# A change to a kernel

A Trainium2 kernel in raw Bass. Each change is traced through the code before it is run; then its result is given, and at the end why.

## The inputs

From the reference program:

~~~python
D_MODEL = 1024
BATCH = 1
SEQ = 256
DEPTH = 1
D_MIX = D_MODEL
ATTN_HEADS = 8
ATTN_HD = 64
ATTN_W = ATTN_HEADS * ATTN_HD
MOBA_BLOCK = 256
MOBA_TOPK = 3
Q_BLOCK = 128
REC_HEADS = 4
REC_DK = 128
REC_DV = 128
REC_W = REC_HEADS * REC_DK
REC_VW = REC_HEADS * REC_DV
REC_CHUNK = 64
PEER_HEADS = 8
PEER_NKEYS = 128
PEER_N = PEER_NKEYS * PEER_NKEYS
PEER_DKEY = 256
PEER_TOPK = 16
PEER_TOKEN_BLOCK = 128
NORM_EPS = 1e-6
IN_WIDTHS = [ATTN_W, ATTN_W, ATTN_W, REC_W, REC_W, REC_VW, REC_VW]
IN_COLS = sum(IN_WIDTHS)
IN_SPLITS = [int(c) for c in np.cumsum(IN_WIDTHS)[:-1]]
DEPTH_2 = 2
CHUNK = 64
HEAD_DIM = 64
CONV_WIDTH = D_MODEL // 2
LRU_WIDTH = D_MODEL // 2
CONV_GROUPS = CONV_WIDTH // HEAD_DIM
LRU_HEADS = LRU_WIDTH // HEAD_DIM
SHORT_CONV_K = 3
LRU_CONV_K = 4
RG_C = 8.0
SB_HEADS = D_MODEL // HEAD_DIM
D_FF = ((8 * D_MODEL // 3 + 255) // 256) * 256
N_MOD = 6
EPS = 1e-6
_drawn_inputs = setup_inputs
def setup_inputs(seed=0):
    out = dict(first_inputs(seed))
    for name, value in second_inputs(seed + 1).items():
        if name != "x":
            out[name + "_2"] = value
    return out
def setup_inputs(seed=0):
    import zlib
    import numpy as np
    out = dict(_drawn_inputs(seed))
    spreads = {}
    factors = {'norm2_g': 4.53,
     'l0_mix_norm_2': 5.714,
     'l0_conv_b_b_2': 64.0,
     'l0_rg_a_b_2': 200.0,
     'l0_rg_x_b_2': 200.0,
     'l0_ffn_norm_2': 43.364,
     'l1_mix_norm_2': 200.0,
     'l1_q_norm_2': 200.0,
     'l1_k_norm_2': 200.0,
     'l1_ffn_norm_2': 53.483}
    for name, (base, spread) in spreads.items():
        noise = np.random.default_rng([zlib.crc32(name.encode()), seed]).standard_normal(out[name].shape)
        drawn = base * np.exp(spread * noise) if base else spread * noise
        out[name] = __import__('jax').numpy.asarray(drawn.astype(out[name].dtype))
    for name, factor in factors.items():
        out[name] = (out[name] * factor).astype(out[name].dtype)
    return out
~~~

## The kernel

This version passes the check below. Parts that the changes do not touch are left out, as marked.

~~~python
from contextlib import ExitStack
import numpy as np
import concourse.bass as bass
from concourse import mybir
F32 = mybir.dt.float32
F32R = mybir.dt.float32r
I32 = mybir.dt.int32
U32 = mybir.dt.uint32
ALU = mybir.AluOpType
ACT = mybir.ActivationFunctionType
AX = mybir.AxisListType
P = 128
D = 1024
T = 256
KT = D // P
# ... lines 16 to 19 left out
SLOTS = PH * TOPK
FF = 2816
FU = FF // P
# ... lines 23 to 25 left out
NEG = -1e30
LAYERS = [("inproj", 14), ("outproj", 4), ("peerq", 8), ("l0in", 10), ("l0out", 4),
          ("ffn0", FU), ("qkv", 12), ("l1out", 4), ("ffn1", FU)]
UNIT0, UNITS = {}, {}
_at = 0
for _name, _n in LAYERS:
    UNIT0[_name], UNITS[_name] = _at, _n
# ... lines 33 to 36 left out
ADA_OPS = 64
# ... lines 38 to 55 left out
MCOL_AT = [5 * 512, 6 * 512, 5 * 512]
# ... lines 57 to 68 left out
def build(nc, xT, cols_d, w_d, alibi_d, masks_d, ident_d, tri_d, blk_d, sbmask_d, iota_d, subk_d, rg_d,
          u_d, v_d, out):
    with ExitStack() as ctx:
        def sb(name, shape, dt=F32):
            return ctx.enter_context(nc.sbuf_tensor(name, shape, dt))
# ... lines 74 to 76 left out
        bank = [psum[:, 512 * i:512 * i + 512] for i in range(8)]
# ... lines 78 to 81 left out
        NORM = bank[7]
# ... lines 83 to 86 left out
        hT = sb("hT", [P, KT, T])
        sq = sb("sq", [P, KT, T])
        rstd = sb("rstd", [P, T])
        lnv = sb("lnv", [P, T])
# ... lines 91 to 93 left out
        mcol = sb("mcol", [P, 96])
        gain = sb("gain", [P, 4, 8])
        silc = sb("silc", [P, 8])
        small = sb("small", [P, 64])
        S = {}
# ... lines 99 to 101 left out
        arena = first.enter_context(nc.sbuf_tensor("arena", [P, ARENA], F32))
        def place(base, items, on=arena):
            at, arena = base, on
            for name, shape, *dt in items:
                n = int(np.prod(shape))
                v = arena[:, at:at + n]
                if dt:
                    v = v.bitcast(dt[0])
                if len(shape) == 2:
                    v = v.rearrange("p (a b) -> p a b", b=shape[1])
                elif len(shape) == 3:
                    v = v.rearrange("p (a b c) -> p a b c", b=shape[1], c=shape[2])
                S[name] = v
                at += n
            assert at <= on.shape[1], (at, items[0][0])
            return at
# ... lines 118 to 133 left out
        sq_flat = sq[:, :, :].rearrange("p a b -> p (a b)")
# ... lines 135 to 145 left out
        xh = sb("xh", [P, KT, T])
        second = sb("second", [P, 12544])
        for n, shape in [(f"{n}{i}", [P, 256]) for i in (0, 1) for n in ("fh", "fl")] + \
                        [("yh", [P, KT, T]), ("yl", [P, KT, T])] + \
                        [(f"{n}{i}", [P, 1024]) for i in (0, 1) for n in ("dhi", "dlo")] + [("xl", [P, KT, T])] + \
                        [(f"{n}{i}", [P, 2048]) for i in (0, 1) for n in ("whi", "wlo")]:
# ... lines 152 to 168 stand in the diff
            return ap.bitcast(F32R)
        def col(name, i=0, n=1):
            return cols[:, COL[name][0] + i:COL[name][0] + i + n]
        x_in = sem("x_in")
# ... lines 173 to 176 left out
        unit_done = sem("unit_done")
# ... lines 178 to 181 left out
        norm_sq, norm_sum, norm_rs, norm_out = (sem(n) for n in (
            "norm_sq", "norm_sum", "norm_rs", "norm_out"))
        h_new = sem("h_new")
# ... lines 185 to 198 left out
        silc_ready, ada_mac, mcol_ps, mcol_ready, lam_a, lam_b = (sem(n) for n in (
            "silc_ready", "ada_mac", "mcol_ps", "mcol_ready", "lam_a", "lam_b"))
        ada_in = [sem(f"ada_in{i}") for i in range(ADA_RING)]
        ada_in_late = [sem(f"ada_in_late{i}") for i in range((ADA_OPS - ADA_LATE) // 2)]
# ... lines 203 to 207 left out
        w_hi, w_lo, d_hi, d_lo, x_hi, x_lo, f_full, f_hi, f_lo = (sem(n) for n in (
# ... lines 209 to 213 left out
        class Order:
            def __init__(self, eng, s):
                self.eng, self.s, self.n = eng, s, 0
            def mark(self, ins):
                ins.then_inc(self.s, 1)
                self.n += 1
                return self.n
            def wait(self, n=None):
                self.eng.wait_ge(self.s, self.n if n is None else n)
        H_MIX, H_F, H_L0, H_FFN0, H_L1, H_FINAL = 4, 20, 28, 36, 44, 52
        def wait_unit_out(eng, g, it=0):
            for name, base, per in (("outproj", 0, 1), ("l0out", H_F, 2), ("l1out", H_FFN0, 2)):
                if UNIT0[name] <= g < UNIT0[name] + UNITS[name]:
                    eng.wait_ge(h_new, base + per * (g - UNIT0[name] + 1))
                    return
            for f in (0, 1):
                j = g - UNIT0[f"ffn{f}"]
                if 0 <= j < FU:
                    eng.wait_ge(f_full, it * 4 + (FU * f + j + 1))
# ... lines 233 to 263 left out
        def _(sp):
# ... lines 265 to 267 left out
            def load_ada(upto):
                for i in range(ada_next[0], min(upto, ADA_OPS)):
                    if i == 3:
                        sp.wait_ge(norm_sum, 1)
# ... lines 272 to 279 left out
            def wait_slot(g, it=0):
# ... lines 281 to 283 left out
                if b >= SPLIT0:
                    for f, k in (("ffn0", 0), ("ffn1", 1)):
                        if UNIT0[f] <= b < UNIT0[f] + FU:
                            sp.wait_ge(d_lo, it * 4 + (b - UNIT0[f] + 1 + FU * k))
# ... lines 288 to 292 left out
                sp.wait_ge(unit_done, it * 4 + (b + 1))
            sp.dma_start(cols[:, :], cols_d).then_inc(x_in, 16)
            sp.dma_start(hT[:, :, :], xT).then_inc(x_in, 16)
# ... lines 296 to 305 left out
            sp.wait_ge(unit_done, SPLIT0)
            sp.wait_ge(mcol_ps, 16)
# ... lines 308 to 317 left out
            sp.wait_ge(h_new, H_FINAL)
            sp.dma_start(out, hT[:, :, :]).then_inc(stored, 16)
            sp.wait_ge(stored, 16)
        @block.gpsimd
        def _(pool):
# ... lines 323 to 330 left out
            seq.wait()
            pool.wait_ge(hg_f, 4)
            g.tensor_scalar(flat(S["kk"]), flat(S["fT"]), -1.0, 1.0, ALU.mult, ALU.add).then_inc(hg_kk, 1)
# ... lines 334 to 348 left out
            pool.wait_ge(h_new, H_MIX)
# ... lines 350 to 374 left out
            for i in range(ADA_OPS):
                if i >= ADA2_RING:
                    pool.wait_ge(ada_mac, ADA_OPS + i - ADA2_RING + 1)
                g.dma_start(ada2_slot[i % ADA2_RING].rearrange("p (u c) -> p u c", u=2), ada_weights(1, i)
                            ).then_inc(ada2_in[i % ADA2_RING], 16)
            pool.wait_ge(h_new, H_FFN0)
            pool.wait_ge(mcol_ps, 32)
            g.dma_start(S["tri"], tri_d).then_inc(late_in, 16)
            g.dma_start(S["blk"], blk_d).then_inc(late_in, 16)
            g.dma_start(S["sbmask"], sbmask_d).then_inc(late_in, 16)
            pool.wait_ge(late_in, 64)
            for h in range(SBH):
                pool.wait_ge(z_w, h + 1)
# ... lines 388 to 390 left out
        @block.scalar
        def _(act):
            a = nc.scalar
# ... lines 394 to 419 stand in the diff
                    act.wait_ge(unit_done, it * 4 + (g - 1))
                a.activation(r32(S[f"whi{g % 2}"]), slot(g, 0, 2048), ACT.Copy).then_inc(w_hi, 1)
            def split_down(f, j, it=0):
                g = UNIT0[f"ffn{f}"] + j
                if j >= 2:
                    act.wait_ge(ffn_used, it * 4 + down_done(f, j - 2))
                a.activation(r32(S[f"dhi{j % 2}"]), slot(g, 2048, 3072), ACT.Copy).then_inc(d_hi, 1)
            def read_unit(g, fn, dst, **kw):
                act.wait_ge(unit_done, g + 1)
# ... lines 429 to 432 left out
            a.activation(silc[:, :], col("c", 0, 8), ACT.Silu).then_inc(silc_ready, 1)
# ... lines 434 to 438 left out
            a.activation(small[:, 8:12], small[:, 4:8], ACT.Sigmoid).then_inc(lam_b, 1)
            load_log_exp()
            act.wait_ge(hg_f, 4)
            a.activation(flat(S["lf"]), flat(S["fT"]), ACT.Ln).then_inc(hg_lf, 1)
            def level_exp(i):
                act.wait_ge(hg_d, 2 * i + 2)
                a.activation(flat(S[f"D{i % 2}"]), flat(S[f"D{i % 2}"]), ACT.Exp).then_inc(hg_e, 1)
# ... lines 446 to 476 left out
            for tt in range(TT):
# ... lines 478 to 480 left out
                a.activation(flat(S["osq"]), bank[2 + tt][:, :], ACT.Square).then_inc(rec_ss, 1)
            act.wait_ge(rec_var, 2)
            seq.mark(a.activation(S["osm"][:, 40:48], S["osm"][:, 32:40], ACT.Ln, scale=1.0 / P, bias=col("eps")))
            seq.wait()
            a.activation(S["osm"][:, 48:56], S["osm"][:, 40:48], ACT.Exp, scale=-0.5).then_inc(rec_rs, 1)
            for tt in range(TT):
                act.wait_ge(rec_t, tt + 1)
                for h in range(RH):
                    a.activation(S["cat"][:, 4 + h, tt * P:(tt + 1) * P], bank[4 + tt][:, h * P:(h + 1) * P],
                                 ACT.Copy, scale=col("recg", h)).then_inc(rec_cat, 1)
# ... lines 491 to 506 left out
            seq.wait()
            a.activation(small[:, 28:32], small[:, 24:28], ACT.Ln, bias=col("one")).then_inc(lam_b, 1)
            def gate_exp(gp):
# ... lines 510 to 512 left out
                a.activation(g3, g3, ACT.Exp).then_inc(gate_e, 1)
# ... lines 514 to 517 left out
            def diag(c, n):
# ... lines 519 to 521 left out
                a.activation(S["diag"][:, c % DIAGS, :], ident[:, :], ACT.Copy,
                             scale=S["wts"][:, n // SLOTS, n % SLOTS:n % SLOTS + 1]).then_inc(diag_ready, 1)
# ... lines 524 to 526 left out
            def tail_square(tt):
                for half in range(2):
                    act.wait_ge(t_add, 2 * tt + half + 1)
                    a.activation(sq[:, 4 * half:4 * half + 4, own(tt)], hT[:, 4 * half:4 * half + 4, own(tt)],
                                 ACT.Square).then_inc(t_sq, 1)
            def tail_first(tt):
                act.wait_ge(t_sum, tt + 1)
                seq.mark(a.activation(lnv[:, own(tt)], TAIL[:, own(tt)], ACT.Ln, scale=1.0 / D, bias=col("eps")))
                seq.wait()
                a.activation(lnv[:, own(1 - tt)], lnv[:, own(tt)], ACT.Exp, scale=-1.0).then_inc(t_rr, 1)
                a.activation(rstd[:, own(tt)], lnv[:, own(tt)], ACT.Exp, scale=-0.5).then_inc(t_rr, 1)
            def tail_second(tt):
# ... lines 539 to 541 left out
                seq.wait()
                a.activation(lnv[:, own(1 - tt)], lnv[:, own(tt)], ACT.Exp, scale=-0.5).then_inc(t_r2, 1)
            def tail_high(tt):
                for k in range(KT):
                    act.wait_ge(t_y, 8 * tt + k + 1)
                    if tt == 0 and k == 0:
                        act.wait_ge(unit_done, SPLIT0)
                        act.wait_ge(hn_t, 4)
                    a.activation(r32(xh[:, k, own(tt)]), sq[:, k, own(tt)], ACT.Identity, bias=mcol[:, k:k + 1]
                                 ).then_inc(x_hi, 1)
            gate_exp(0)
            gelu(0)
            for c, n in enumerate(V_PE):
# ... lines 555 to 567 left out
                if n in (190, 196):
                    if n == 190:
                        act.wait_ge(idx_ready, len(BATCH))
                        act.wait_ge(mcol_ps, 16)
# ... lines 572 to 582 left out
            for j in range(2):
                act.wait_ge(unit_done, G0 + j + 1)
# ... lines 585 to 595 left out
            for b in range(8):
                act.wait_ge(rg_ps, b // 2 + 1)
                dst = S["rT"] if b < 4 else S["iT"]
                a.activation(dst[:, b % 4, :], bank[2 + b // 2][:, 256 * (b % 2):256 * (b % 2) + 256], ACT.Sigmoid,
                             bias=col("ba" if b < 4 else "bx", b % 4)).then_inc(rg_sig, 1)
# ... lines 601 to 611 left out
            a.activation(flat(S["l1"]), flat(S["tT"]), ACT.Ln, scale=2.0).then_inc(lru_l, 1)
            a.activation(flat(S["l2"]), flat(S["tT"]), ACT.Ln, bias=col("one")).then_inc(lru_l, 1)
            split(G0 + 9)
            act.wait_ge(lru_d, 1)
            a.activation(flat(S["l1"]), flat(S["l1"]), ACT.Exp, scale=0.5).then_inc(lru_s, 1)
            split(G0 + 10)
            act.wait_ge(cat0_full, 1)
            a.activation(r32(flat(S["cat0h"][:, 4:8, :])), flat(S["hs"]), ACT.Copy).then_inc(cat0_hi, 1)
            wait_unit_out(act, G0 + 8)
# ... lines 621 to 631 stand in the diff
                def hidden(j, u, it):
                    act.wait_ge(unit_done, it * 4 + (G0 + u + 1))
                    if not isinstance(j, int) or j >= 2:
                        act.wait_ge(f_full, it * 4 + (n0 + u - 1))
                    a.activation(S[f"sg{u % 2}"], bank[(G0 + u) % 2][:, 0:256], ACT.Silu).then_inc(ffn_silu, 1)
                    act.wait_ge(f_full, it * 4 + (n0 + u + 1))
                    if not isinstance(j, int) or j >= 2:
                        act.wait_ge(ffn_used, it * 4 + down_done(f, u - 2))
                    a.activation(r32(S[f"fh{u % 2}"]), S[f"fa{u % 2}"], ACT.Copy).then_inc(f_hi, 1)
                def body(j, u, it):
                    hidden(j, u, it)
                    split(G0 + u + 2, it)
                    split_down(f, u + 2, it)
                body(0, 0, 0)
                body(1, 1, 0)
                looped(act, 2, FU - 4, body)
                for j in range(FU - 4, FU):
                    hidden(j, j, 0)
                    if j < FU - 2:
                        split(G0 + j + 2)
                        split_down(f, j + 2)
# ... lines 653 to 659 stand in the diff
                a.activation(S["rsh"][:, i, :], bank[2 + i % 2][:, :], ACT.Ln, scale=1.0 / HD, bias=col("eps")
                             ).then_inc(qk_ln, 1)
            for i in range(8):
                dst = flat((S["qT"] if i < 4 else S["kT"])[:, 2 * (i % 4):2 * (i % 4) + 2, :])
                read_unit(G0 + i, ACT.Copy, dst)
                split(G0 + i + 2)
# ... lines 666 to 668 left out
                a.activation(S["sqh"][:, i % 2, :], dst, ACT.Square).then_inc(qk_sq, 1)
# ... lines 670 to 672 left out
            for c in range(4):
                read_unit(G0 + 8 + c, ACT.Copy, S["vrow"][:, :, 256 * c:256 * c + 256])
                split(G0 + 10 + c)
                for i in (2 * c, 2 * c + 1):
                    act.wait_ge(qk_ln, i + 1)
                    a.activation(S["rsh"][:, i, :], S["rsh"][:, i, :], ACT.Exp, scale=-0.5).then_inc(qk_rs, 1)
            def z_first(h):
# ... lines 680 to 682 left out
                seq.wait()
                seq.mark(a.activation(S[f"ez{b}"], S[f"az{b}"], ACT.Exp, scale=-1.0))
                seq.wait()
                if h >= 2:
                    act.wait_ge(z_sp, h - 1)
                a.activation(S[f"lz{b}"], S[f"ez{b}"], ACT.Ln, bias=col("one")).then_inc(z_ln, 1)
            def z_second(h):
# ... lines 690 to 692 left out
                a.activation(S[f"wz{h % 2}"], S[f"ls{h % 2}"], ACT.Exp).then_inc(z_w, 1)
            def z_copy(pr):
                act.wait_ge(z_o, 2 * pr + 2)
                a.activation(r32(S["oTh"][:, pr, :]), bank[6 + pr % 2][:, 0:256], ACT.Copy).then_inc(z_out, 1)
            for h in range(SBH + 3):
                if h < SBH:
                    z_first(h)
                if 0 <= h - 1 < SBH:
# ... lines 701 to 711 stand in the diff
            v = nc.vector
            seq = Order(dve, dve_seq)
            def norm(n, gains, dst):
                dve.wait_ge(norm_rs, n + 1)
                for k in range(KT):
                    v.scalar_tensor_tensor(dst[:, k, :], hT[:, k, :], gains[:, k:k + 1], rstd[:, :],
# ... lines 718 to 728 stand in the diff
                                ALU.subtract).then_inc(w_lo, 1)
            def split_down(f, j, it=0):
                g, n = UNIT0[f"ffn{f}"] + j, FU * f + j
                dve.wait_ge(d_hi, it * 4 + (n + 1))
                v.tensor_tensor(r32(S[f"dlo{j % 2}"]), slot(g, 2048, 3072), S[f"dhi{j % 2}"],
                                ALU.subtract).then_inc(d_lo, 1)
            ada_next = [0]
            def ada_ops(upto):
                for i in range(ada_next[0], upto):
                    layer, j = i // ADA_OPS, i % ADA_OPS
                    k = j % 8
                    if layer:
                        w, acc = ada2_slot[j % ADA2_RING], ada2_acc[j // 8]
                        dve.wait_ge(ada2_in[j % ADA2_RING], 16 * (j // ADA2_RING + 1))
                    else:
                        (w, landed_ada, count), acc = ada_slot(j), ada_acc[j // 8]
                        dve.wait_ge(landed_ada, count)
                    if i == 0:
                        dve.wait_ge(silc_ready, 1)
                    if k == 0:
                        v.tensor_scalar(acc, w, silc[:, k:k + 1], None, ALU.mult).then_inc(ada_mac, 1)
                    else:
                        dve.wait_ge(ada_mac, i)
                        v.scalar_tensor_tensor(acc, w, silc[:, k:k + 1], acc, ALU.mult, ALU.add).then_inc(ada_mac, 1)
                ada_next[0] = max(ada_next[0], upto)
            def modulation(ps, lo, hi):
                seq.mark(v.tensor_tensor(mcol[:, lo:hi], psum[:, ps:ps + hi - lo], col("adab", lo, hi - lo), ALU.add))
                seq.wait()
                for i, (n, c) in enumerate((("mix0", 8), ("ffng0", 32), ("mix1", 56), ("ffng1", 80))):
                    if lo <= c < hi:
                        seq.mark(v.scalar_tensor_tensor(gain[:, i, :], mcol[:, c:c + 8], 1.0, col(n, 0, 8),
                                                        ALU.add, ALU.mult))
                seq.wait()
            def read_unit(g, dst):
                dve.wait_ge(unit_done, g + 1)
                v.tensor_copy(dst, bank[g % 2][:, :]).then_inc(unit_out[g % 2], 1)
            dve.wait_ge(x_in, 48)
            v.tensor_tensor(small[:, 4:8], col("lb", 0, 4), col("lb", 4, 4), ALU.subtract).then_inc(lam_a, 1)
            v.tensor_scalar(small[:, 16:20], col("lam", 0, 4), -1.0, None, ALU.mult).then_inc(dve_seq, 1)
            seq.n += 1
            seq.wait()
            v.tensor_tensor(small[:, 20:24], small[:, 16:20], col("lam", 0, 4), ALU.max).then_inc(lam_a, 1)
# ... lines 771 to 774 left out
            seq.wait()
            wait_unit_out(dve, 2)
            wait_unit_out(dve, 3)
            for h in range(RH):
                v.tensor_scalar(S["fT"][:, h, :], S["fT"][:, h, :], small[:, 12 + h:13 + h], small[:, 8 + h:9 + h],
                                ALU.mult, ALU.add).then_inc(hg_f, 1)
            seq.mark(v.memset(flat(S["D1"]), 1.0))
            seq.wait()
# ... lines 783 to 788 left out
            def level_diff(i):
# ... lines 790 to 795 left out
                v.tensor_tensor(Dd[:, :, 0, :], ref, cum[:, :, 0, :], ALU.subtract).then_inc(hg_d, 1)
                v.tensor_tensor(Dd[:, :, 1, :], cum[:, :, 1, :], ref, ALU.subtract).then_inc(hg_d, 1)
# ... lines 798 to 809 left out
            def at_logits(i):
# ... lines 811 to 814 left out
                v.tensor_tensor(S[f"L{b}"], bank[4][:, :], S["alibi"][:, i, :], ALU.add).then_inc(at_l, 1)
# ... lines 816 to 821 left out
                seq.wait()
                v.tensor_scalar(m, m, -1.0, None, ALU.mult).then_inc(at_mx, 1)
            def at_norm(i):
# ... lines 825 to 830 left out
                seq.wait()
# ... lines 832 to 834 left out
            def at_store(i):
                dve.wait_ge(at_o, i + 1)
                p0 = 64 * (i % 2)
                if i < 4:
                    c = 2 * (i // 2)
                    v.tensor_copy(S["cat"][p0:p0 + 64, c:c + 2, P:T],
                                  bank[6][p0:p0 + 64, 0:T].rearrange("p (a t) -> p a t", a=2)).then_inc(at_cat, 1)
# ... lines 842 to 846 left out
            for u in range(4, 14):
                if u in (6, 7):
                    read_unit(u, flat(S["ka"][:, 2 * (u - 6):2 * (u - 6) + 2, :]))
                if u in (8, 9, 10, 11):
                    c = u % 2
                    dst = S["va"] if u < 10 else S["irow"]
                    dve.wait_ge(unit_done, u + 1)
# ... lines 854 to 1045 left out
            for n in range(ROWS):
# ... lines 1047 to 1059 left out
                if n == 40:
# ... lines 1061 to 1063 left out
                    seq.wait()
# ... lines 1065 to 1067 left out
                if n == 55:
                    dve.wait_ge(mcol_ps, 16)
                    modulation(MCOL_AT[0], 0, 48)
                    seq.mark(v.tensor_tensor(gg, col("normf", 0, 8), gain[:, 0, :], ALU.mult))
                    v.tensor_tensor(gf2, col("normf", 0, 8), col("normf", 0, 8), ALU.mult).then_inc(mcol_ready, 1)
                    dve.wait_ge(mcol_ready, 1)
# ... lines 1074 to 1105 left out
            for k in range(4):
# ... lines 1107 to 1117 left out
                if k < 3:
                    seq.wait()
                if k in (0, 2):
                    split(G0 + 4 + k // 2)
            def product(j):
                dve.wait_ge(unit_done, G0 + j + 1)
# ... lines 1124 to 1128 left out
            def conv(k):
                if k:
                    seq.wait()
# ... lines 1132 to 1139 left out
            def conv_gate(j):
                dve.wait_ge(unit_done, G0 + j + 1)
# ... lines 1142 to 1144 left out
            def low(half, src, n):
                dve.wait_ge(cat0_hi, n)
                v.tensor_tensor(r32(flat(S["cat0l"][:, 4 * half:4 * half + 4, :])), flat(src),
                                flat(S["cat0h"][:, 4 * half:4 * half + 4, :]), ALU.subtract).then_inc(cat0_ready, 1)
# ... lines 1149 to 1158 left out
            v.tensor_tensor(flat(S["l1"]), flat(S["l1"]), flat(S["l2"]), ALU.subtract).then_inc(lru_d, 1)
# ... lines 1160 to 1165 left out
            for b in range(LH):
                v.tensor_tensor_scan(S["hs"][:, b, :], S["aT"][:, b, :], S["bT"][:, b, :], 0.0,
                                     ALU.mult, ALU.add).then_inc(lru_s, 1)
# ... lines 1169 to 1174 left out
            seq.wait()
            conv_gate(8)
            conv_gate(9)
            low(0, S["cv"], 2)
# ... lines 1179 to 1193 stand in the diff
                    fa, fh, fl = (S[f"{n}{u % 2}"] for n in ("fa", "fh", "fl"))
                    dve.wait_ge(ffn_silu, it * 4 + (FU * f + u + 1))
                    if not isinstance(j, int) or j >= 2:
                        dve.wait_ge(f_lo, it * 4 + (FU * f + u - 1))
                    v.tensor_tensor(fa, S[f"sg{u % 2}"], bank[(G0 + u) % 2][:, 256:512], ALU.mult
                                    ).then_inc(f_full, 1)
                    dve.wait_ge(f_hi, it * 4 + (FU * f + u + 1))
# ... lines 1201 to 1207 stand in the diff
                    split(G0 + u + 2, it)
                    ada_late(3 * u + 2)
                    split_down(f, u + 2, it)
                    ada_late(3 * u + 3)
                body(0, 0, 0)
                body(1, 1, 0)
                if f == 0:
                    for j in range(2, FU - 4):
                        body(j, j, 0)
                else:
                    looped(dve, 2, FU - 4, body)
                for j in range(FU - 4, FU):
                    hidden(j, j, 0)
                    ada_late(3 * j + 3)
# ... lines 1222 to 1229 stand in the diff
                                           mcol[:, m0 + k:m0 + k + 1], hT[:, k, :], ALU.mult, ALU.add
                                           ).then_inc(h_new, 1)
# ... lines 1232 to 1246 stand in the diff
                dst = flat((S["qT"] if i < 4 else S["kT"])[:, 2 * (i % 4):2 * (i % 4) + 2, :])
                dve.wait_ge(qk_rs, i + 1)
                v.scalar_tensor_tensor(dst, dst, small[:, 44:45] if i < 4 else col("kn"), S["rsh"][:, i, :],
# ... lines 1250 to 1255 stand in the diff
                z = bank[2 + b][:, 0:384]
                dve.wait_ge(z_ln, h + 1)
                v.scalar_tensor_tensor(S[f"sp{b}"], z, 0.0, S[f"lz{b}"], ALU.max, ALU.add).then_inc(z_sp, 1)
                dve.wait_ge(z_sp, h + 1)
# ... lines 1260 to 1263 left out
                v.scalar_tensor_tensor(S[f"ls{b}"], z, 1.0, S[f"sp{b}"], ALU.mult, ALU.subtract).then_inc(z_ls, 1)
            def z_second(h):
# ... lines 1266 to 1268 left out
                v.tensor_tensor(S[f"ls{b}"], S[f"ls{b}"], bank[4 + b][:, 0:384], ALU.add).then_inc(z_arg, 1)
            def z_low(pr):
                dve.wait_ge(z_out, pr + 1)
                v.tensor_tensor(r32(S["oTl"][:, pr, :]), bank[6 + pr % 2][:, 0:256], S["oTh"][:, pr, :],
                                ALU.subtract).then_inc(z_lo, 1)
# ... lines 1274 to 1277 left out
                    z_first(h)
                if h >= 4 and h % 2 == 0 and (h - 4) // 2 < 8:
                    z_low((h - 4) // 2)
# ... lines 1281 to 1295 stand in the diff
                    wait_unit_out(pe, g - 2, it)
            def features(g, src, ready=None):
                w = slot(g, 0, 2048).rearrange("p (b k c) -> p b k c", b=2, k=KT)
                for b in range(2):
                    for k in range(KT):
                        if ready is not None and b == 0:
                            pe.wait_ge(ready[0], ready[1] + k + 1)
                        ins = t.matmul(bank[g % 2][:, b * T:(b + 1) * T], w[:, b, k, :], src[:, k, :],
                                       start=(k == 0), stop=(k == KT - 1))
                ins.then_inc(unit_done, 1)
            def rows(g, src):
                w = slot(g, 0, 2048).rearrange("p (b k c) -> p b k c", b=2, k=KT)
                for tt in range(TT):
                    for k in range(KT):
                        ins = t.matmul(bank[g % 2][:, tt * 256:tt * 256 + 256].rearrange("p (b c) -> p b c", b=2),
                                       src[:, k, tt * P:(tt + 1) * P], w[:, :, k, :],
                                       start=(k == 0), stop=(k == KT - 1))
                ins.then_inc(unit_done, 1)
            THREE = ((0, 0), (0, 1), (1, 0))
            def split_features(g, hi, lo, ready=None):
# ... lines 1316 to 1329 stand in the diff
                wait_unit_out(pe, g - 2)
                w = [S[f"{n}{g % 2}"].rearrange("p (b k c) -> p b k c", b=2, k=KT) for n in ("whi", "wlo")]
                for tt in range(TT):
                    for k in range(KT):
                        for i, j in THREE:
                            ins = t.matmul(bank[g % 2][:, tt * 256:tt * 256 + 256].rearrange("p (b c) -> p b c", b=2),
                                           r32((hi, lo)[j][:, k, tt * P:(tt + 1) * P]), r32(w[i][:, :, k, :]),
                                           start=(k == 0 and i + j == 0), stop=(k == KT - 1 and i == 1))
                ins.then_inc(unit_done, 1)
# ... lines 1339 to 1450 left out
            def scores(b):
                tt, h, n = BATCH[b]
                wait_unit_out(pe, UNIT0["peerq"] + h + n - 1)
# ... lines 1454 to 1461 left out
            def columns(layer, lo, hi, ps):
                for m in range(lo, hi):
                    pe.wait_ge(ada_mac, ADA_OPS * layer + 8 * (m // 2) + 8)
                    acc = (ada2_acc if layer else ada_acc)[m // 2]
                    for c in range(3):
                        at = ADA_COLS * (m % 2) + c * P
                        o = ps + 3 * (m - lo) + c
                        ins = t.matmul(psum[:, o:o + 1], acc[:, at:at + P], ones[:, 0:1], start=True, stop=True)
                    ins.then_inc(mcol_ps, 1)
# ... lines 1471 to 1484 left out
            def v_row(c, n):
# ... lines 1486 to 1488 left out
                if n == 0:
                    wait_unit_out(pe, UNIT0["peerq"] + 6)
                    wait_unit_out(pe, UNIT0["peerq"] + 7)
                if n == SLOTS:
                    pe.wait_ge(sc_in, 9)
                    pe.wait_ge(mcol_ready, 1)
# ... lines 1495 to 1544 left out
            w = [S[f"{n}{g % 2}"].rearrange("p (b k c) -> p b k c", b=2, k=KT) for n in ("whi", "wlo")]
            for half in (1, 0):
                pe.wait_ge(cat0_ready, 2 - half)
                for b in range(2):
                    for k in range(4 * half, 4 * half + 4):
                        for i, jj in THREE:
                            ins = t.matmul(bank[g % 2][:, b * T:(b + 1) * T], r32(w[i][:, b, k, :]),
                                           r32(S[("cat0h", "cat0l")[jj]][:, k, :]),
                                           start=(b == 0 and k == 4 and i + jj == 0),
# ... lines 1554 to 1561 stand in the diff
                    g = G0 + u
                    pe.wait_ge(w_lo, it * 4 + (g - SPLIT0 + 1))
                    if isinstance(j, int) and j < 2:
                        wait_unit_out(pe, g - 2)
# ... lines 1566 to 1579 stand in the diff
                    pe.wait_ge(f_lo, it * 4 + (FU * f + u + 1))
                    w = [S[f"{n}{u % 2}"].rearrange("p (n c) -> p n c", n=KT) for n in ("dhi", "dlo")]
                    first = isinstance(j, int) and j == 0
                    last = isinstance(j, int) and j == FU - 1
                    for n in range(KT):
                        for i, jj in THREE:
                            ins = t.matmul(bank[2 + n // 2][:, 256 * (n % 2):256 * (n % 2) + 256],
                                           r32(w[i][:, n, :]), r32(S[f"{('fh', 'fl')[jj]}{u % 2}"]),
                                           start=(first and n % 2 == 0 and i + jj == 0), stop=(last and i == 1),
                                           skip_group_check=True)
# ... lines 1590 to 1592 left out
                        ins.then_inc(ffn_used, 1)
                def both(j, u, it):
                    gate_up(j, u, it)
                    down(j - 1, u - 1, it)
# ... lines 1597 to 1607 stand in the diff
                if i >= 2:
                    pe.wait_ge(qk_ln, i - 1)
                t.matmul(bank[2 + i % 2][:, :], S["blk"], S["sqh"][:, i % 2, :], start=True, stop=True
                         ).then_inc(qk_sum, 1)
            for j in range(12):
                if j < 8:
                    split_features(G0 + j, xh, xl, 24 if j == 0 else None)
                else:
                    split_rows(G0 + j, xh, xl)
                if j == 0:
# ... lines 1618 to 1623 stand in the diff
            def z_scores(h):
                if h == 0:
                    pe.wait_ge(qk_ready, 8)
                if h >= 2:
                    pe.wait_ge(z_ls, h - 1)
                p0, pr = 64 * (h % 2), h // 2
                q, k = S["qT"][p0:p0 + 64, pr, :], S["kT"][p0:p0 + 64, pr, :]
                o = bank[2 + h % 2]
                t.matmul(o[:, 0:T], k[:, 0:P], q, start=True, stop=True)
                t.matmul(o[:, T:T + P], k[:, P:T], q[:, P:T], start=True, stop=True).then_inc(z_ps, 1)
            def z_after(h):
                pe.wait_ge(z_lk, h + 1)
                if h == 1:
                    pe.wait_ge(mcol_ready, 2)
# ... lines 1638 to 1644 left out
            def z_value(h):
# ... lines 1646 to 1651 left out
                t.matmul(o[:, 0:T], S["vrow"][:, 0, h * HD:(h + 1) * HD], w[:, 0:T], start=True, stop=False,
                         skip_group_check=True)
                t.matmul(o[:, P:T], S["vrow"][:, 1, h * HD:(h + 1) * HD], w[:, T:T + P], start=False, stop=True,
                         skip_group_check=True).then_inc(z_o, 1)
            for h in range(SBH + 2):
                if h < SBH:
                    z_scores(h)
                if 0 <= h - 1 < SBH:
                    z_after(h - 1)
                if 0 <= h - 2 < SBH:
# ... lines 1662 to 1669 stand in the diff
    return w.reshape(8, 128, n, 2, 128).transpose(2, 1, 3, 0, 4).reshape(n, 128, 2048)
def ffn_tiles(gate, up, down):
    n = gate.shape[1] // 128
    g, u = (w.reshape(8, 128, n, 128).transpose(2, 1, 0, 3).reshape(n, 128, 1024) for w in (gate, up))
# ... lines 1674 to 1683 left out
    w["l0out"] = tiles(I["l0_w_out_2"])
    w["ffn0"] = ffn_tiles(*(I[f"l0_ffn_w_{n}_2"] for n in ("gate", "up", "down")))
    w["qkv"] = tiles(I["l1_w_qkv_2"])
    w["l1out"] = tiles(I["l1_w_out_2"])
    w["ffn1"] = ffn_tiles(*(I[f"l1_ffn_w_{n}_2"] for n in ("gate", "up", "down")))
# ... lines 1689 to 1711 left out
def constants():
    q, k = np.arange(256)[:, None], np.arange(256)[None, :]
    alibi = np.zeros((128, 6, 512), np.float32)
    for i in range(6):
        for c in range(2 if i < 4 else 4):
            slope = np.float32(2.0 ** (-8.0 * (at_head(i, c) + 1) / HEADS))
            bias = np.where(k <= q, -slope * (q - k).astype(np.float32), np.float32(NEG)).astype(np.float32)
# ... lines 1719 to 1724 left out
    before = (s < t).astype(np.float32)
# ... lines 1726 to 1745 left out
~~~

## The check

Each version is built for the chip and then run in the instruction-level simulator with its race detector on. The run must end, and the outputs must be finite and agree with the reference within bounds. A version can fail by a data race, a semaphore race, a deadlock, NaN or inf, wrong values, a read of memory that it has not written, or a refusal by the build. The simulator fills memory that was never written with NaN and refuses most reads of bytes that still belong to an earlier tile. The race detector takes semaphore waits and drains, with what follows from them, as order. Queue order serves between TensorE's matmuls and transposes, except in the row-tile case below; on another engine it does not order a compute instruction's write after an earlier compute instruction's read, whatever the distance. It also counts as data races, when nothing orders them, two engines on one PSUM bank and 32-partition quadrant, reads included; two matmuls from different row tiles of one tiling mode into one bank and quadrant; and two Pool instructions in which different Q7 cores both read or both write the same 16 partitions, the cores being counted from each operand's start partition. A wait on an engine's compute instruction covers its earlier compute instructions. Most reads of SBUF or PSUM bytes last written under another tensor's name are refused, padding included.

## Change 1, to the kernel above

~~~diff
--- before.py
+++ after.py
@@ -152,17 +152,19 @@
             tensor = sb(n, shape)
             S[n] = tensor[:, :, :] if len(shape) == 3 else tensor[:, :]
         xl = S["xl"]
+        S["sqh"] = sb("sqh", [P, 2, 512])[:, :, :]
         place(0, [("rxp", (4, 259)), ("gg", (4, 256)), ("ac", (4, 256)), ("prod", (4, 258)), ("xr", (4, 256)),
                   ("cv", (4, 256)), ("rT", (4, 256)), ("iT", (4, 256)), ("aT", (4, 256)), ("tT", (4, 256)),
                   ("l1", (4, 256)), ("rgw", (8, 128))], second)
         S["ix"], S["l2"], S["bT"], S["hs"] = S["iT"], S["rT"], S["l1"], S["tT"]
         place(0, [(f"{n}{i}", (256,)) for i in (0, 1) for n in ("sg", "fa")], second)
-        place(0, [("qT", (8, 256)), ("kT", (8, 256)), ("vrow", (2, 1024))] +
+        place(0, [("qT", (8, 256)), ("kT", (8, 256)), ("spare", (2048,))] +
                  [(f"{n}{i}", (384,)) for n in ("az", "ez", "lz", "sp", "lk", "ls", "wz") for i in (0, 1)] +
                  [("tri", (128,)), ("blk", (128,)), ("sbmask", (2, 384))], second)
         ada2_slot = [second[:, 7168 + ADA_STEP * i:7168 + ADA_STEP * (i + 1)] for i in range(ADA2_RING)]
         ada2_acc = [second[:, 1024 + ADA_STEP * i:1024 + ADA_STEP * (i + 1)] for i in range(8)]
-        place(6144, [("rsh", (8, 512)), ("sqh", (2, 512))], second)
+        place(7168, [("rsh", (8, 512))], second)
+        S["vrow"] = sq_flat.rearrange("p (a b) -> p a b", b=1024)
         S["cat0h"] = S["oTh"] = S["yh"]
         S["cat0l"] = S["oTl"] = S["yl"]
         def r32(ap):
@@ -394,26 +396,30 @@
             seq = Order(act, act_seq)
             def load_log_exp():
                 a.preload_act_table_set("natural_log_exp_and_others")
-            def norm(n, need_h, xn_free=None, shift=None):
+            def squares(n, ks, need_h=None):
+                for k in ks:
+                    if need_h is not None:
+                        act.wait_ge(h_new, need_h - KT + k + 1)
+                    a.activation(sq[:, k, :], hT[:, k, :], ACT.Square).then_inc(norm_sq, 1)
+            def rsqrt(n):
+                act.wait_ge(norm_sum, n + 1)
+                seq.mark(a.activation(lnv[:, :], NORM[:, 0:T], ACT.Ln, scale=1.0 / D, bias=col("eps")))
+                seq.wait()
+                a.activation(rstd[:, :], lnv[:, :], ACT.Exp, scale=-0.5).then_inc(norm_rs, 1)
+            def norm(n, need_h):
                 if n:
                     load_log_exp()
-                if need_h and shift is None:
+                if need_h:
                     act.wait_ge(h_new, need_h)
+                squares(n, range(KT))
+                rsqrt(n)
+            def high(n, shift, xn_free):
                 for k in range(KT):
-                    if shift is not None:
-                        act.wait_ge(h_new, need_h - KT + k + 1)
-                    a.activation(sq[:, k, :], hT[:, k, :], ACT.Square).then_inc(norm_sq, 1)
-                act.wait_ge(norm_sum, n + 1)
-                seq.mark(a.activation(lnv[:, :], NORM[:, 0:T], ACT.Ln, scale=1.0 / D, bias=col("eps")))
-                seq.wait()
-                a.activation(rstd[:, :], lnv[:, :], ACT.Exp, scale=-0.5).then_inc(norm_rs, 1)
-                if shift is not None:
-                    for k in range(KT):
-                        act.wait_ge(norm_out, 8 * n + k + 1)
-                        if k == 0:
-                            act.wait_ge(unit_done, xn_free)
-                        a.activation(r32(xh[:, k, :]), sq[:, k, :], ACT.Identity, bias=shift[:, k:k + 1]
-                                     ).then_inc(x_hi, 1)
+                    act.wait_ge(norm_out, 8 * n + k + 1)
+                    if k == 0:
+                        act.wait_ge(unit_done, xn_free)
+                    a.activation(r32(xh[:, k, :]), sq[:, k, :], ACT.Identity, bias=shift[:, k:k + 1]
+                                 ).then_inc(x_hi, 1)
             def split(g, it=0):
                 act.wait_ge(landed[g % RING], it * 16 + 16 * (g // RING + 1))
                 if g >= SPLIT0 + 2:
@@ -621,11 +627,19 @@
             wait_unit_out(act, G0 + 9)
             a.activation(r32(flat(S["cat0h"][:, 0:4, :])), flat(S["cv"]), ACT.Copy).then_inc(cat0_hi, 1)
             split(G0 + 11)
-            for j in range(4):
-                split(UNIT0["l0out"] + 2 + j)
-                if j >= 2:
-                    split_down(0, j - 2)
-            norm(2, H_L0, UNIT0["ffn0"], shift=mcol[:, 24:32])
+            def into_ffn(f, n, need_h, shift):
+                G0 = UNIT0[f"ffn{f}"]
+                for j in range(3):
+                    split(G0 - 2 + j)
+                    if j == 2:
+                        split_down(f, 0)
+                    squares(n, (2 * j, 2 * j + 1), need_h)
+                squares(n, (6, 7), need_h)
+                rsqrt(n)
+                high(n, shift, G0)
+                split(G0 + 1)
+                split_down(f, 1)
+            into_ffn(0, 2, H_L0, mcol[:, 24:32])
             def silu(f):
                 G0 = UNIT0[f"ffn{f}"]
                 n0 = FU * f
@@ -653,7 +667,10 @@
                     elif f == 0:
                         split(G0 + j + 2)
             silu(0)
-            norm(3, H_FFN0, UNIT0["qkv"], shift=mcol[:, 48:56])
+            load_log_exp()
+            squares(3, range(KT), H_FFN0)
+            rsqrt(3)
+            high(3, mcol[:, 48:56], UNIT0["qkv"])
             G0 = UNIT0["qkv"]
             def qk_log(i):
                 act.wait_ge(qk_sum, i + 1)
@@ -701,11 +718,7 @@
                     z_second(h - 1)
                 if h >= 3 and h % 2 == 1 and (h - 3) // 2 < 8:
                     z_copy((h - 3) // 2)
-            for j in range(4):
-                split(UNIT0["l1out"] + 2 + j)
-                if j >= 2:
-                    split_down(1, j - 2)
-            norm(4, H_L1, UNIT0["ffn1"], shift=mcol[:, 72:80])
+            into_ffn(1, 4, H_L1, mcol[:, 72:80])
             silu(1)
         @block.vector
         def _(dve):
@@ -718,11 +731,15 @@
                                            ALU.mult, ALU.mult).then_inc(norm_out, 1)
             def norm_split(n, gains, shift):
                 dve.wait_ge(norm_sum, n + 1)
-                norm(n, gains, sq)
-                for k in range(KT):
-                    dve.wait_ge(x_hi, 8 * n + k + 1)
-                    v.scalar_tensor_tensor(r32(xl[:, k, :]), sq[:, k, :], shift[:, k:k + 1], xh[:, k, :],
-                                           ALU.add, ALU.subtract).then_inc(x_lo, 1)
+                dve.wait_ge(norm_rs, n + 1)
+                for k in range(KT + 1):
+                    if k < KT:
+                        v.scalar_tensor_tensor(sq[:, k, :], hT[:, k, :], gains[:, k:k + 1], rstd[:, :],
+                                               ALU.mult, ALU.mult).then_inc(norm_out, 1)
+                    if k:
+                        dve.wait_ge(x_hi, 8 * n + k)
+                        v.scalar_tensor_tensor(r32(xl[:, k - 1, :]), sq[:, k - 1, :], shift[:, k - 1:k],
+                                               xh[:, k - 1, :], ALU.add, ALU.subtract).then_inc(x_lo, 1)
             def split(g, it=0):
                 dve.wait_ge(w_hi, it * 4 + (g - SPLIT0 + 1))
                 v.tensor_tensor(r32(S[f"wlo{g % 2}"]), slot(g, 0, 2048), S[f"whi{g % 2}"],
@@ -1179,15 +1196,16 @@
             split(G0 + 11)
             def gated_residual(name, m0, f):
                 for j in range(4):
-                    split(UNIT0[name] + j + 2)
-                    if j >= 2:
-                        split_down(f, j - 2)
                     g = UNIT0[name] + j
                     dve.wait_ge(unit_done, g + 1)
                     for k in (2 * j, 2 * j + 1):
                         ins = v.scalar_tensor_tensor(hT[:, k, :], bank[g % 2][:, 256 * (k % 2):256 * (k % 2) + 256],
                                                      mcol[:, m0 + k:m0 + k + 1], hT[:, k, :], ALU.mult, ALU.add)
                         ins.then_inc(h_new, 1)
+                    if j < 3:
+                        split(g + 2)
+                    if j == 2:
+                        split_down(f, 0)
             def swiglu(f, m0):
                 G0 = UNIT0[f"ffn{f}"]
                 def hidden(j, u, it):
@@ -1201,7 +1219,7 @@
                     v.tensor_tensor(r32(fl), fa, fh, ALU.subtract).then_inc(f_lo, 1)
                 def ada_late(n):
                     if f == 0:
-                        ada_ops(min(ADA_OPS + n, 2 * ADA_OPS))
+                        ada_ops(min(ADA_OPS + n + 1, 2 * ADA_OPS))
                 def body(j, u, it):
                     hidden(j, u, it)
                     ada_late(3 * u + 1)
@@ -1222,8 +1240,11 @@
                     if j < FU - 2:
                         split(G0 + j + 2)
                         split_down(f, j + 2)
-                    elif f == 0:
+                    elif f == 0 and j == FU - 2:
                         split(G0 + j + 2)
+                if f == 0:
+                    dve.wait_ge(mcol_ps, 22)
+                    modulation(MCOL_AT[1], 48, 66)
                 for k in range(KT):
                     dve.wait_ge(bank_full, 4 * f + k // 2 + 1)
                     v.scalar_tensor_tensor(hT[:, k, :], bank[2 + k // 2][:, 256 * (k % 2):256 * (k % 2) + 256],
@@ -1232,15 +1253,13 @@
             gated_residual("l0out", 16, 0)
             dve.wait_ge(h_new, H_L0)
             norm_split(2, gain[:, 1, :], mcol[:, 24:32])
+            split(UNIT0["ffn0"] + 1)
+            split_down(0, 1)
             swiglu(0, 40)
             dve.wait_ge(h_new, H_FFN0)
-            dve.wait_ge(mcol_ps, 22)
-            modulation(MCOL_AT[1], 48, 66)
+            G0 = UNIT0["qkv"]
+            split(G0 + 1)
             norm_split(3, gain[:, 2, :], mcol[:, 48:56])
-            dve.wait_ge(mcol_ps, 32)
-            modulation(MCOL_AT[2], 66, 96)
-            v.tensor_copy(small[:, 46:47], col("one")).then_inc(mcol_ready, 1)
-            G0 = UNIT0["qkv"]
             for i in range(10):
                 split(G0 + 2 + i)
             for i in range(8):
@@ -1250,6 +1269,9 @@
                                        ALU.mult, ALU.mult).then_inc(qk_ready, 1)
             split(G0 + 12)
             split(G0 + 13)
+            dve.wait_ge(mcol_ps, 32)
+            modulation(MCOL_AT[2], 66, 96)
+            v.tensor_copy(small[:, 46:47], col("one")).then_inc(mcol_ready, 1)
             dve.wait_ge(late_in, 64)
             def z_first(h):
                 b = h % 2
@@ -1281,15 +1303,20 @@
             gated_residual("l1out", 64, 1)
             dve.wait_ge(h_new, H_L1)
             norm_split(4, gain[:, 3, :], mcol[:, 72:80])
+            split(UNIT0["ffn1"] + 1)
+            split_down(1, 1)
             swiglu(1, 88)
         @block.tensor
         def _(pe):
             t = nc.tensor
-            def norm(n):
-                for k in range(KT):
+            def sums(n, ks):
+                for k in ks:
                     pe.wait_ge(norm_sq, 8 * n + k + 1)
                     ins = t.matmul(NORM[:, 0:T], ones[:, :], sq[:, k, :], start=(k == 0), stop=(k == KT - 1))
-                ins.then_inc(norm_sum, 1)
+                    if k == KT - 1:
+                        ins.then_inc(norm_sum, 1)
+            def norm(n):
+                sums(n, range(KT))
             def unit_start(g, it=0, regs=False):
                 pe.wait_ge(landed[g % RING], it * 16 + 16 * (g // RING + 1))
                 if g >= 2:
@@ -1316,14 +1343,15 @@
                 pe.wait_ge(w_lo, g - SPLIT0 + 1)
                 wait_unit_out(pe, g - 2)
                 w = [S[f"{n}{g % 2}"].rearrange("p (b k c) -> p b k c", b=2, k=KT) for n in ("whi", "wlo")]
-                for b in range(2):
-                    for k in range(KT):
-                        if ready is not None and b == 0:
-                            pe.wait_ge(x_lo, ready + k + 1)
-                        for i, j in THREE:
-                            ins = t.matmul(bank[g % 2][:, b * T:(b + 1) * T], r32(w[i][:, b, k, :]),
-                                           r32((hi, lo)[j][:, k, :]), start=(k == 0 and i + j == 0),
-                                           stop=(k == KT - 1 and i == 1))
+                order = [(b, k) for b in range(2) for k in range(KT)] if ready is None else \
+                        [(b, k) for k in range(KT) for b in range(2)]
+                for b, k in order:
+                    if ready is not None and b == 0:
+                        pe.wait_ge(x_lo, ready + k + 1)
+                    for i, j in THREE:
+                        ins = t.matmul(bank[g % 2][:, b * T:(b + 1) * T], r32(w[i][:, b, k, :]),
+                                       r32((hi, lo)[j][:, k, :]), start=(b == 0 and k == 0 and i + j == 0),
+                                       stop=(k == KT - 1 and i == 1), skip_group_check=True)
                 ins.then_inc(unit_done, 1)
             def split_rows(g, hi, lo):
                 pe.wait_ge(w_lo, g - SPLIT0 + 1)
@@ -1554,8 +1582,10 @@
                                            stop=(k == 3 and i == 1), skip_group_check=True)
             ins.then_inc(unit_done, 1)
             for j in range(1, 4):
+                if j == 3:
+                    sums(2, range(0, 4))
                 split_features(g + j, S["cat0h"], S["cat0l"])
-            norm(2)
+            sums(2, range(4, KT))
             def swiglu(f):
                 G0 = UNIT0[f"ffn{f}"]
                 def gate_up(j, u, it):
@@ -1566,14 +1596,16 @@
                     else:
                         pe.wait_ge(f_full, it * 4 + (FU * f + u - 1))
                     w = [S[f"{n}{g % 2}"].rearrange("p (b k c) -> p b k c", b=2, k=KT) for n in ("whi", "wlo")]
-                    for b in range(2):
-                        for k in range(KT):
-                            if isinstance(j, int) and j == 0 and b == 0:
-                                pe.wait_ge(x_lo, 16 * (1 + f) + k + 1)
-                            for i, jj in THREE:
-                                ins = t.matmul(bank[g % 2][:, b * T:(b + 1) * T], r32(w[i][:, b, k, :]),
-                                               r32((xh, xl)[jj][:, k, :]), start=(k == 0 and i + jj == 0),
-                                               stop=(k == KT - 1 and i == 1))
+                    paced = isinstance(j, int) and j == 0
+                    order = [(b, k) for k in range(KT) for b in range(2)] if paced else \
+                            [(b, k) for b in range(2) for k in range(KT)]
+                    for b, k in order:
+                        if paced and b == 0:
+                            pe.wait_ge(x_lo, 16 * (1 + f) + k + 1)
+                        for i, jj in THREE:
+                            ins = t.matmul(bank[g % 2][:, b * T:(b + 1) * T], r32(w[i][:, b, k, :]),
+                                           r32((xh, xl)[jj][:, k, :]), start=(b == 0 and k == 0 and i + jj == 0),
+                                           stop=(k == KT - 1 and i == 1), skip_group_check=True)
                     ins.then_inc(unit_done, 1)
                 def down(j, u, it):
                     pe.wait_ge(d_lo, it * 4 + (FU * f + u + 1))
@@ -1597,11 +1629,12 @@
                 gate_up(0, 0, 0)
                 both(1, 1, 0)
                 looped(pe, 2, FU, both)
+                if f == 0:
+                    columns(1, 0, 6, MCOL_AT[1])
                 down(FU - 1, FU - 1, 0)
             swiglu(0)
-            columns(1, 0, 6, MCOL_AT[1])
             norm(3)
-            columns(1, 6, 16, MCOL_AT[2])
+            columns(1, 6, 8, MCOL_AT[2])
             G0 = UNIT0["qkv"]
             def qk_sums(i):
                 pe.wait_ge(qk_sq, i + 1)
@@ -1618,6 +1651,7 @@
                     pe.wait_ge(late_in, 64)
                 if 1 <= j <= 8:
                     qk_sums(j - 1)
+            columns(1, 8, 16, MCOL_AT[2] + 6)
             pe.wait_ge(qk_ln, 8)
             wait_unit_out(pe, G0 + 10)
             wait_unit_out(pe, G0 + 11)
@@ -1662,8 +1696,10 @@
                     z_value(h - 2)
             pe.wait_ge(z_lo, 8)
             for j in range(4):
+                if j == 3:
+                    sums(4, range(0, 4))
                 split_features(UNIT0["l1out"] + j, S["oTh"], S["oTl"])
-            norm(4)
+            sums(4, range(4, KT))
             swiglu(1)
 def tiles(w):
     n = w.shape[1] // 256
~~~

### Trace

1. Hunks in diff order.
- Allocation: `sqh` becomes its own tensor. `vrow` becomes a view of `sq_flat`. 2048 floats named `spare` take vrow's old place, and `rsh` moves from 6144 to 7168 in `second`.
- ACT norm: split into `squares`, `rsqrt`, `norm` and `high` (sq, lnv, rstd, xh; `norm_sq`, `norm_rs`, `x_hi`).
- ACT `into_ffn`: interleaves splits with squares for norms 2 and 4. Norm 3 is spelled out.
- DVE `norm_split`: norm and low part are interleaved (sq, xl, `norm_out`, `x_lo`).
- DVE `gated_residual`: splits follow the residual and stop at j = 2, with `split_down(f, 0)`. G0+1 and `split_down(f, 1)` move after the norm.
- DVE swiglu: `ada_late` is one op ahead, the last split is later, and `modulation(MCOL_AT[1], 48, 66)` comes before the residual.
- DVE qkv: `split(G0 + 1)` precedes the norm. The wait for `mcol_ps` 32, with its modulation, moves after the q/k work.
- PE: `sums` is partial, k-outer order for the first units, `skip_group_check`, `start` only at b == 0.
- PE: `columns(1, 0, 6)` goes inside swiglu 0. `columns(1, 6, 16)` becomes (6, 8) before the qkv loop and (8, 16) after it, at `MCOL_AT[2] + 6`.

2. Space in `second`: qT 0–2048, kT 2048–4096, spare 4096–6144, fourteen tiles of 384 to 11520, tri to 11648, blk to 11776, sbmask to 12544. The size is 12544, so it fits exactly. `sqh` adds 4 KiB per partition in SBUF; the total cannot be formed, since ARENA and other sizes are left out.

3. Does the later `columns(1, 8, 16)` still find its accumulators? `columns` places m in `acc[m // 2]`, two groups of `ADA_COLS`, with three columns of 128 each, so ADA_COLS is 384 and a step of 768 fits. Eight accumulators run 1024–7168. Those for m = 8..15 are 4–7, at 4096–7168. ACT writes qT and kT at 0–4096 and rsh at 7168–11264 in the loop; vrow is in sq. None touches 4096–7168. The move of vrow and rsh serves exactly this.

4. Is vrow in sq safe? Its first write is `read_unit(G0 + 8 + c, ...)`, which waits for unit_done of qkv unit 8. PE reached it after unit 0, whose eight `x_lo` waits cover all of DVE's reads of sq for norm 3. PE's own norm sums of sq are earlier on its queue. The next write of sq, `squares(4, ...)`, waits on h_new from l1out, which PE issues after every z_value. Both ends are ordered, and the bytes stay under the name sq.

5. `into_ffn(0)` against PE. Before l0out unit 3, PE runs `sums(2, range(0, 4))`, needing norm_sq 20. ACT gives it after split(l0out+2), squares 0–1, split(l0out+3), squares 2–3. Those need h_new from residuals 0 and 1, which need units 0 and 1 only. DVE's j = 0 supplies the split for unit 2, j = 1 that for unit 3, j = 2 that for ffn unit 0. No loop. G0+1 and its down half come after the norm on both engines, before unit 1 of the ffn. ACT's w_hi order and DVE's w_lo order are the same increasing order.

6. DVE `norm_split`, k = 0: norm_out, no low part. k = 1: norm_out, then wait x_hi 8n+1, low part 0. k = 8: low part 7 only. ACT's `high` waits norm_out 8n+k+1, which is issued before the matching x_hi wait. This closes.

7. Accumulation order. In k-outer order the first matmul is b = 0, k = 0 with `start`, which clears the bank's bits. b = 1, k = 0 then finds clear bits in its disjoint columns and overwrites, as the Trainium skill's PSUM page describes for two groups sharing a bank. In b-outer order the same holds, since b = 1 begins with bits clear in its columns.

8. ada pacing: `columns(1, 0, 6)` needs ada_mac 64 + 8·2 + 8 = 88 and sits before `down(FU - 1)`. DVE's ada_ops reach min(64 + 3·21 + 3 + 1, 128) = 128 in its last hidden step without waiting on that down. Afterwards it waits for mcol_ps 22, which the columns give: 16 from layer 0 and 6 here. Bank 6 is outside the down banks 2–5. This closes.

9. Who else waits on `mcol_ps`? `columns` increments it once per m, since `ins.then_inc(mcol_ps, 1)` stands in the m loop. New counts: 16 after layer 0, 22 after (0, 6), 24 after (6, 8), and 32 only after (8, 16). Pool's block has no hunk: `pool.wait_ge(h_new, H_FFN0)`, `pool.wait_ge(mcol_ps, 32)`, and only then the DMAs of tri, blk and sbmask, each `.then_inc(late_in, 16)`.

10. Who waits on late_in? Inside PE's qkv loop the printed `pe.wait_ge(late_in, 64)` stands just ahead of `if 1 <= j <= 8: qk_sums(j - 1)`, because `qk_sums` reads `S["blk"]`. Can late_in reach 64 without Pool's three? Those add 48, and Pool itself waits for 64 right after them, so only 16 comes from elsewhere; the most before them is 16. So PE stops in the loop at its first trips, with mcol_ps at 24.

11. The cycle: PE at late_in 64 ← Pool's DMAs ← Pool at mcol_ps 32 ← `columns(1, 8, 16, ...)`, which is behind the loop on PE's own in-order queue. Before the change columns(1, 6, 16) preceded the loop, so 32 arrived first. Could a left-out line raise mcol_ps? DVE's own wait for 32 and the sums 16 + 16 match the columns alone. DVE waits at qk_rs, ACT at qk_sum, SP at h_new: all stop.

12. Weighing: the sq alias is the riskiest memory change, and step 4's unit_done and h_new waits close it. No race was found before the stop. The cycle of step 11 does not depend on timing, so the forecast is a deadlock in the qkv phase.

Verdict before the run: it deadlocks (chance of passing: 3 in 100).

### Result

The version deadlocked.

~~~text
DeadlockException: Deadlock detected!
simulate(): machine quiescent with 18 timeline(s) still parked — deadlock:
  core 0 I-10385: parked on SemWait { wait: SyncWait { sync_type: semaphore, id: 103, ant_name: Some("late_in"), wait_mode: sem_ge_imm, wait_value: Some(64), wait_reg: None }, receive_overhead_ns: 12 }
  core 0 I-11904: parked on SemWait { wait: SyncWait { sync_type: semaphore, id: 227, ant_name: Some("w_lo"), wait_mode: sem_ge_reg, wait_value: None, wait_reg: Some("SP_tmp_349") }, receive_overhead_ns: 0 }
  core 0 I-2635: parked on SemWait { wait: SyncWait { sync_type: semaphore, id: 189, ant_name: Some("mcol_ps"), wait_mode: sem_ge_imm, wait_value: Some(32), wait_reg: None }, receive_overhead_ns: 8 }
  core 0 I-3974: parked on SemWait { wait: SyncWait { sync_type: semaphore, id: 108, ant_name: Some("unit_done"), wait_mode: sem_ge_imm, wait_value: Some(64), wait_reg: None }, receive_overhead_ns: 8 }
  core 0 I-6756: parked on SemWait { wait: SyncWait { sync_type: semaphore, id: 226, ant_name: Some("w_hi"), wait_mode: sem_ge_imm, wait_value: Some(40), wait_reg: None }, receive_overhead_ns: 7 }
[cut]
~~~

## Trying a fix

Steps 9 to 11 found it: `late_in` 64 is PE's wait and `mcol_ps` 32 is Pool's. The three DMAs write floats 11520 to 12544, never `ada2_acc`, so a repair need not wait for the columns: here it waits for DVE's last slot read, `ada_mac` 128. The later `columns(1, 8, 16)` can stay.

~~~diff
--- before.py
+++ after.py
@@ -381,5 +381,5 @@
                             ).then_inc(ada2_in[i % ADA2_RING], 16)
             pool.wait_ge(h_new, H_FFN0)
-            pool.wait_ge(mcol_ps, 32)
+            pool.wait_ge(ada_mac, 2 * ADA_OPS)
             g.dma_start(S["tri"], tri_d).then_inc(late_in, 16)
             g.dma_start(S["blk"], blk_d).then_inc(late_in, 16)
~~~

DVE reaches `ada_mac` 128 inside the first swiglu, before the `h_new` count that Pool already waits for, so the DMAs go out and PE's loop continues to the later columns. `rsh` ends at 11264, below `tri`. The remaining risk is a race that the stop hid, in the `sq` alias, bank 5 or the moved splits; the printed waits appear to cover them. Chance of passing: 85 in 100.

The patched version passed the check.

The run confirms that the cycle is gone and shows no second fault; the patched version was not run on a chip. The patch cures the fault and gives up nothing. Pool's `h_new` wait at `H_FFN0` already follows DVE's last slot read on DVE, so the new wait is redundant and deleting the `mcol_ps` wait alone would leave the same order.

## Why change 1 failed

A wait can end only if no increment it needs lies behind another wait that depends on it. The rule comes from the code. Before the change, `columns(1, 6, 16, ...)` stood ahead of PE's qkv loop, so its increments did not depend on the DMAs that Pool issues after its wait for `mcol_ps` 32. A chip would hang as well; the Trainium skill's page on hangs lists an unsatisfiable set of semaphore waits as a cause (not run).

The trace in hindsight. Steps 9 and 10 decided it: 24 against 32, with Pool's DMAs behind that wait.

Step 11, "DVE waits at qk_rs, ACT at qk_sum, SP at h_new": the message shows `w_hi` 40, awaited by DVE in `split`, `unit_done` 64, likely ACT's `read_unit(G0 + 1)`, and `w_lo` with a register named `SP_tmp_349`, likely SP.

Step 8, "= 128 in its last hidden step": 64 + 3·20 + 3 + 1 is already 128 at j = 20, one step before the last.

Step 10's 16 from elsewhere and step 9's 16 for layer 0 rest on left-out lines; Pool's and PE's waits support them. In the passing run the checker raised no objection to the `sq` alias, which stays in the patched version.

To carry over. When a block that raises a semaphore is moved later on an in-order queue, list every engine's waits on a count that needs the block's increments, including engines without a hunk, and check whether an instruction that the block now follows depends on one of them.
